# A change to a kernel

A Trainium2 kernel in raw Bass. Each change is traced through the code before it is run; then its result is given, and at the end why.

## The inputs

From the reference program:

~~~python
D_MODEL = 1024
BATCH = 1
SEQ = 512
DEPTH = 2
N_MIXERS = 4
EXPAND = 2
D_INNER = EXPAND * D_MODEL
NORM_EPS = 1e-6
ROPE_THETA = 10000.0
Q_BLOCK = 128
A_HEADS = 16
A_HEAD_DIM = D_INNER // A_HEADS
A_IDX_HEADS = 16
A_IDX_DIM = 64
A_TOPK_MAX = 256
A_SPLITS = (A_HEADS * A_HEAD_DIM, A_HEAD_DIM, A_HEAD_DIM, A_IDX_HEADS * A_IDX_DIM, A_IDX_DIM, A_IDX_HEADS, D_INNER)
B_HEADS = 16
B_HEAD_DIM = D_INNER // B_HEADS
B_CONFIGS = ((128, 1), (512, 4), (2048, 16))
C_HEADS = 8
C_QK_DIM = D_MODEL // C_HEADS
C_V_DIM = D_INNER // C_HEADS
C_CHUNK = 128
C_SPLITS = (C_HEADS * C_QK_DIM, C_HEADS * C_QK_DIM, D_INNER, D_INNER)
D_HEADS = 16
D_K_DIM = D_INNER // D_HEADS
D_V_DIM = D_INNER // D_HEADS
D_CHUNK = 64
kernel_name = "hybrid_dsa_dilated_retnet_hgrn2_trunk"
_drawn_inputs = setup_inputs
def setup_inputs(seed: int = 0) -> dict:
    key = jax.random.key(seed)
    ks = jax.random.split(key, 13)
    a_cols = sum(A_SPLITS)
    c_cols = sum(C_SPLITS)
    na, nb_, nc, nd = (_n_layers_of(m) for m in range(N_MIXERS))
    def w(k, shape, fan_in):
        return jax.random.normal(k, shape, jnp.float32) * (fan_in ** -0.5)
    return {
        "x": jax.random.normal(ks[0], (BATCH, SEQ, D_MODEL), jnp.float32),
        "norm_g": 1.0 + 0.02 * jax.random.normal(ks[1], (DEPTH, D_MODEL), jnp.float32),
        "final_g": 1.0 + 0.02 * jax.random.normal(ks[2], (D_MODEL,), jnp.float32),
        "a_w_in": w(ks[3], (na, D_MODEL, a_cols), D_MODEL),
        "a_w_out": w(ks[4], (na, D_INNER, D_MODEL), D_INNER),
        "b_w_in": w(ks[5], (nb_, D_MODEL, 4 * D_INNER), D_MODEL),
        "b_w_out": w(ks[6], (nb_, D_INNER, D_MODEL), D_INNER),
        "c_w_in": w(ks[7], (nc, D_MODEL, c_cols), D_MODEL),
        "c_w_out": w(ks[8], (nc, D_INNER, D_MODEL), D_INNER),
        "d_w_in": w(ks[9], (nd, D_MODEL, 4 * D_INNER), D_MODEL),
        "d_w_out": w(ks[10], (nd, D_INNER, D_MODEL), D_INNER),
        "hgrn_lb_logits": 0.5 * jax.random.normal(ks[11], (DEPTH, D_INNER), jnp.float32),
    }
def setup_inputs(seed=0):
    import zlib
    import numpy as np
    out = dict(_drawn_inputs(seed))
    spreads = {}
    factors = {'norm_g': 4.63, 'final_g': 2.786}
    for name, (base, spread) in spreads.items():
        noise = np.random.default_rng([zlib.crc32(name.encode()), seed]).standard_normal(out[name].shape)
        drawn = base * np.exp(spread * noise) if base else spread * noise
        out[name] = __import__('jax').numpy.asarray(drawn.astype(out[name].dtype))
    for name, factor in factors.items():
        out[name] = (out[name] * factor).astype(out[name].dtype)
    return out
~~~

## The kernel

This version passes the check below. Parts that the changes do not touch are left out, as marked.

~~~python
from contextlib import ExitStack
import numpy as np
import concourse.bass as bass
from concourse import mybir
F32 = mybir.dt.float32
F32R = mybir.dt.float32r
ALU = mybir.AluOpType
ACT = mybir.ActivationFunctionType
P = 128
D_MODEL, SEQ, D_INNER = 1024, 512, 2048
KT = D_MODEL // P
QB = SEQ // P
HEADS, HEAD_DIM = 16, 128
IDX_HEADS, IDX_DIM = 16, 64
# ... lines 15 to 22 left out
OFF = [P * i * (i + 1) // 2 for i in range(QB)]
COLS = P * QB * (QB + 1) // 2
T_OFF = [0, SEQ, SEQ + 3 * P, SEQ + 5 * P]
LATE_GATES = 2
# ... lines 27 to 30 left out
G_IQ = [1, 2, 3, 6, 7, 8, 9, 10]
G_V, G_K = 5, 11
G_Z = [4] + list(range(12, 12 + EARLY_GATES - 2))
G_Q = [G_Z[-1] + 1] + list(range(G_Z[-1] + 3, G_Z[-1] + 2 + HEADS + LATE_GATES))
G_Z += [G_Q[0] + 1] + G_Q[HEADS:]
G_OUT = [G_Q[-1] + 1, 0]
G_B = G_OUT[0] + HEADS
G_OUT[1] = G_B + 4 * HEADS
TILES = G_OUT[1] + HEADS
SLOTS = 4
AHEAD = 3
N_B = G_OUT[0]
PROJECTIONS = N_B + 4 * HEADS
# ... lines 44 to 51 stand in the diff
assert TOP_K == P == 8 * HEADS and T_OFF[-1] + P == COLS
ALL = slice(0, SEQ)
CHOOSING = slice(TOP_K, SEQ)
M_ORDER = (0, 1, 2, 3, 4, 6, 7, 5)
ENDING = 3
FEATURES = D_MODEL // 2
S_BANK, T_BANK = 2, 5
# ... lines 59 to 67 left out
GROUPS = (((0, 1, 0, 1),), ((0, 2, 1, 3),), ((0, 2, 2, 3), (2, 1, 7, 1)), ((0, 2, 3, 3), (2, 2, 8, 1)))
def turned_before(n):
# ... lines 70 to 78 stand in the diff
            return ctx.enter_context(nc.sbuf_tensor(name, shape, dt))
        def sem(name):
            return ctx.enter_context(nc.semaphore(name))
        ps = ctx.enter_context(nc.psum_tensor("ps", [P, 8, SEQ], F32))
        w_raw = sb("w_raw", [P, 2, D_MODEL])
        w_hi = sb("w_hi", [P, SLOTS, D_MODEL], F32R)
        w_lo = sb("w_lo", [P, SLOTS, D_MODEL], F32R)
# ... lines 86 to 105 stand in the diff
        v_lo = sb("v_lo", [P, SEQ], F32R)
        bias_a = sb("bias_a", [P, COLS])
# ... lines 108 to 110 left out
        v_f = probs[:, 0:SEQ]
        iwT = v_f[0:IDX_HEADS, :]
# ... lines 113 to 118 stand in the diff
        o_hi = sb("o_hi", [P, 2, SEQ], F32R)
        o_lo = sb("o_lo", [P, 2, SEQ], F32R)
        o_his = [o_hi[:, 0, :], o_hi[:, 1, :], k_hi, v_hi[:, :]]
# ... lines 122 to 127 stand in the diff
        h_turned = [score[:, 0:SEQ]] + [h[:, m - 1, :] for m in range(1, KT)]
        gain_rows = table[:, 2:4, :]
# ... lines 130 to 134 left out
        inv_turned = sb("inv_turned", [P, QB])
# ... lines 136 to 142 left out
        last_high, last_low = last_both[:, 0:P], last_both[:, P:2 * P]
# ... lines 144 to 153 left out
        w_hi_ready, w_lo_ready, early_lo_ready, tile_done = (
            sem("w_hi_ready"), sem("w_lo_ready"), sem("early_lo_ready"), sem("tile_done"))
# ... lines 156 to 159 left out
        tables_scaled = sem("tables_scaled")
# ... lines 161 to 165 left out
        silu_ready, eps_ready = sem("silu_ready"), sem("eps_ready")
        h_rows_ready, gain_rows_landed = sem("h_rows_ready"), sem("gain_rows_landed")
        root_bias_ready, rows_gained, last_gained = sem("root_bias_ready"), sem("rows_gained"), sem("last_gained")
        rows_scaled, last_scaled = sem("rows_scaled"), sem("last_scaled")
        bank_read = {b: sem(f"bank_read{b}") for b in (0, 1, 3, 4, 6, 7)}
# ... lines 171 to 177 left out
        v_turned, v_hi_ready, v_lo_ready = sem("v_turned"), sem("v_hi_ready"), sem("v_lo_ready")
# ... lines 179 to 183 left out
        probs_turned, pT_hi_ready, pT_lo_ready, o_done, gated_ready = (
            sem("probs_turned"), sem("pT_hi_ready"), sem("pT_lo_ready"), sem("o_done"), sem("gated_ready"))
        o_lo_ready, o_hi_ready, y_done, residual_ready = (
# ... lines 187 to 198 stand in the diff
        def hi_count(g):
# ... lines 200 to 205 stand in the diff
            else:
                eng.wait_ge(w_lo_ready, lo_count(g))
        block = ctx.enter_context(nc.Block())
        @block.sync
        def _(sp):
# ... lines 211 to 237 left out
            sp.dma_start(bias_a[:, 0:P], causal_bias).then_inc(causal_landed, 16)
            load_tile(5)
            sp.dma_start(table[:, 0:2, :], rope_tables[:, 0:2, :]).then_inc(table_landed, 16)
# ... lines 241 to 248 stand in the diff
                sp.dma_start(out[at // 2, at % 2], out_parts[:, at, :]).then_inc(out_stored, 16)
            sp.wait_ge(last_scaled, 1)
            sp.dma_start(out[QB - 1, 1], last_part).then_inc(out_stored, 16)
            sp.wait_ge(out_stored, 16 * KT)
        @block.tensor
        def _(pe):
# ... lines 255 to 260 left out
            def spread(bank, diagonals):
                pe.wait_ge(diagonal_ready, diagonals)
                pe.wait_ge(ones_r_ready, 1)
                pe.matmul(ps[:, bank, :], ones_r[:, :], diag_hi, start=True, stop=False)
                pe.matmul(ps[:, bank, :], ones_r[:, :], diag_lo, start=False, stop=True).then_inc(spread_done, 1)
# ... lines 266 to 275 stand in the diff
                n = n_of(g)
                if 0 in part:
                    if TURN[n]:
                        pe.wait_ge(bank_read[BANK[n]], TURN[n])
                    wait_for_tile(pe, g)
                for at in part:
# ... lines 282 to 307 stand in the diff
                for i in range(1, QB):
                    last = pe.transpose(ps[:, T_BANK, (i - 1) * IDX_HEADS:i * IDX_HEADS],
# ... lines 310 to 357 left out
            def last_key_block(n, high, low):
                cols = slice(T_OFF[QB - 1], COLS)
# ... lines 360 to 395 stand in the diff
                blk = slice(m * P, (m + 1) * P)
# ... lines 397 to 442 left out
            def head_a(hd):
                query, attend, finish = hd < HEADS + LATE_GATES, 2 <= hd < HEADS + 2, 3 <= hd < HEADS + 3
                last = hd == HEADS + LATE_GATES - 1
                if attend:
                    scores(hd - 2, q_hi[:, hd % 2, :], q_lo[:, hd % 2, :], R_Q + hd - 2)
# ... lines 448 to 454 stand in the diff
                    project(G_Q[hd + 1], range(0, LEAD))
# ... lines 456 to 458 left out
                    turn_probs(hd - 2)
# ... lines 460 to 485 stand in the diff
                    rows_block(t, m, t == 0, False)
            def last_head():
# ... lines 488 to 497 left out
                for bank in (6, 7):
# ... lines 499 to 505 stand in the diff
                for t in range(2):
                    rows_block(t, T_BANK, t == 0, False).then_inc(tile_done, 1)
# ... lines 508 to 582 left out
        @block.scalar
# ... lines 584 to 592 stand in the diff
            def norm():
                for at, m in enumerate(M_ORDER):
# ... lines 595 to 642 left out
            def relu(t):
                for s in range(2):
                    for kk, i in enumerate((3, 2, 1)):
                        act.wait_ge(idx_done, 6 * t + 3 * s + kk + 1)
                        bank = ps[:, (S_BANK, T_BANK)[s] + i - 1, 0:(i + 1) * P]
                        act.activation(bank, bank, ACT.Relu).then_inc(rel_ready, 1)
# ... lines 649 to 669 stand in the diff
                if by_vector:
# ... lines 671 to 673 left out
                for i in range(QB):
                    act.wait_ge(scores_read, n * QB + i + 1)
                    cols = slice(OFF[i], OFF[i] + (i + 1) * P)
# ... lines 677 to 688 left out
            def turned_hi(n):
                act.wait_ge(blocks_turned, turned_before(n)[1] + 1)
                act.wait_ge(o_done, n)
                for part in (slice(0, CUT), slice(CUT, COLS)):
# ... lines 693 to 698 stand in the diff
                    act.wait_ge(tile_done, G_OUT[layer] + (t - 2 if t < 4 else t - 3))
                act.activation(o_his[t % 4], gated[:, t, :], ACT.Copy).then_inc(o_hi_ready, 1)
            def head_a(hd):
                attend, rope = 2 <= hd < HEADS + 2, 1 <= hd < HEADS + 1
# ... lines 703 to 713 left out
                if hd > HEADS:
                    z = hd - LATE_GATES - 1
                    silu(z, z, G_Z[z])
# ... lines 717 to 753 stand in the diff
                    if t < HEADS - 2:
                        split_o(layer, t + 2)
# ... lines 756 to 824 left out
            act.preload_act_table(ACT.Exp)
            for hd in range(2, HEADS + 3):
# ... lines 827 to 834 stand in the diff
            for hd in range(HEADS):
# ... lines 836 to 839 left out
        def _(dve):
            def norm():
                for at, m in enumerate(M_ORDER):
# ... lines 843 to 847 left out
                    if at:
                        dve.wait_ge(u_hi_ready, KT + at)
# ... lines 850 to 866 stand in the diff
                dve.wait_ge(y_done, KT - 1 + at + 1)
# ... lines 868 to 925 left out
            def scale_values(g):
                n = n_of(g)
                dve.wait_ge(tile_done, g + 1)
# ... lines 929 to 935 stand in the diff
            def first_rope():
                n, half = n_of(G_B), P // 2
# ... lines 938 to 948 left out
            def key_rope():
# ... lines 950 to 958 left out
                dve.tensor_tensor(rotated[:, R_K % 2, :], by_cos[:, :], by_sin[:, :],
                                  ALU.add).then_inc(rotated_ready, 1)
# ... lines 961 to 967 stand in the diff
                                      ALU.mult).then_inc(sin_ready, 1)
                dve.wait_ge(sin_ready, 2 * past + 2)
                dve.tensor_tensor(ps[:, BANK[n], :], ps[:, BANK[n], :], scaled[:, 0, :], ALU.mult).then_inc(cos_ready, 1)
                dve.wait_ge(cos_ready, past + 1)
                dve.wait_ge(rope_lo_ready, r - 1)
                dve.tensor_tensor(rotated[:, r % 2, :], ps[:, BANK[n], :], by_sin[:, :],
                                  ALU.add).then_inc(bank_read[BANK[n]], 1)
# ... lines 975 to 1056 left out
            def probs_lo(n):
                for b, (at, end) in enumerate(((0, T_OFF[1]), (T_OFF[1], T_OFF[2]), (T_OFF[2], COLS))):
                    dve.wait_ge(pT_hi_ready, turned_before(n)[0] * 3 + b + 1)
                    dve.tensor_tensor(pT_lo[:, at:end], ps[:, T_BANK + b, 0:end - at],
                                      pT_hi[:, at:end].bitcast(F32), ALU.subtract).then_inc(pT_lo_ready, 1)
            def v_part():
# ... lines 1063 to 1092 stand in the diff
                                  ALU.subtract).then_inc(o_lo_ready, 1)
            def head_a(hd):
# ... lines 1095 to 1108 left out
                    gate(hd - 3, hd - 3)
# ... lines 1110 to 1133 stand in the diff
                    invert(n + 1)
# ... lines 1135 to 1248 left out
        def _(pool):
            def split_w(g, moved=0):
# ... lines 1251 to 1257 stand in the diff
                    pool.wait_ge(squares_ready, at + 1)
# ... lines 1259 to 1303 left out
            def head_a(hd):
                attend, rope = 2 <= hd < HEADS + 2, 1 <= hd < HEADS + 1
# ... lines 1306 to 1308 left out
                    normalise(hd - 2)
# ... lines 1310 to 1328 stand in the diff
                    if G_OUT[layer] + t + 2 < TILES:
# ... lines 1330 to 1362 left out
            for hd in range(HEADS + 3):
# ... lines 1364 to 1371 stand in the diff
            gain_parts()
# ... lines 1373 to 1388 left out
    return tables.astype(np.float32), dilated, causal, np.eye(P, dtype=np.float32)
def tiles_of(w):
    n = w.shape[1] // P
    return w.reshape(KT, P, n, P).transpose(2, 1, 0, 3).reshape(n, P, D_MODEL)
def kernel(**inputs):
    from concourse import bacc
    from concourse.bass_utils import run_bass_kernel_spmd
    a_in, b_in = np.asarray(inputs["a_w_in"])[0], np.asarray(inputs["b_w_in"])[0]
    ends = np.cumsum([D_INNER, HEAD_DIM, HEAD_DIM, IDX_HEADS * IDX_DIM, IDX_DIM, IDX_HEADS])
    aq, ak, av, aiq, aik, aiw, az = np.split(a_in, ends, axis=1)
    first = np.zeros((D_MODEL, P), a_in.dtype)
    first[:, 0:IDX_DIM], first[:, IDX_DIM:IDX_DIM + IDX_HEADS] = aik, aiw
    weights = np.empty((TILES, P, D_MODEL), a_in.dtype)
    weights[G_IK], weights[G_V], weights[G_K] = tiles_of(first)[0], tiles_of(av)[0], tiles_of(ak)[0]
# ... lines 1403 to 1411 stand in the diff
    last_gains = np.broadcast_to(np.asarray(inputs["final_g"]).reshape(1, 2, SEQ), (P, 2, SEQ))
# ... lines 1413 to 1427 left out
~~~

## The check

Each version is built for the chip and then run in the instruction-level simulator with its race detector on. The run must end, and the outputs must be finite and agree with the reference within bounds. A version can fail by a data race, a semaphore race, a deadlock, NaN or inf, wrong values, a read of memory that it has not written, or a refusal by the build. The simulator fills memory that was never written with NaN and refuses most reads of bytes that still belong to an earlier tile. The race detector takes semaphore waits and drains, with what follows from them, as order. Queue order serves between TensorE's matmuls and transposes, except in the row-tile case below; on another engine it does not order a compute instruction's write after an earlier compute instruction's read, whatever the distance. It also counts as data races, when nothing orders them, two engines on one PSUM bank and 32-partition quadrant, reads included; two matmuls from different row tiles of one tiling mode into one bank and quadrant; and two Pool instructions in which different Q7 cores both read or both write the same 16 partitions, the cores being counted from each operand's start partition. A wait on an engine's compute instruction covers its earlier compute instructions. Most reads of SBUF or PSUM bytes last written under another tensor's name are refused, padding included.

## Change 1, to the kernel above

~~~diff
--- before.py
+++ after.py
@@ -44,8 +44,58 @@
 BANK = [n % 2 for n in range(PROJECTIONS)]
 BANK[2:6] = [3, 0, 4, 1]
 BANK[N_B:] = [(0, 1, 6, 7)[i % 4] for i in range(4 * HEADS)]
-assert (G_B + 2) % SLOTS + 1 < SLOTS
 TURN = [BANK[:n].count(BANK[n]) for n in range(PROJECTIONS)]
+GROUP = 4
+GROUPS_OF_HEADS = HEADS // GROUP
+QUARTERS = 4
+HALF = D_MODEL // 2
+def second_tiles():
+    order = [("q", 0), ("k", 0), ("v", 0, 0), ("v", 0, 1)]
+    for p in range(GROUPS_OF_HEADS):
+        h = GROUP * p
+        order += [("v", p, 2), ("v", p, 3), ("q", h + 1), ("k", h + 1), ("q", h + 2), ("k", h + 2), ("z", h), ("z", h + 1),
+                  ("z", h + 2), ("z", h + 3), ("q", h + 3), ("k", h + 3)]
+        if p < GROUPS_OF_HEADS - 1:
+            order += [("v", p + 1, 0), ("v", p + 1, 1), ("q", h + GROUP), ("k", h + GROUP)]
+    return {name: G_B + i for i, name in enumerate(order)}
+def second_ends():
+    ends = []
+    for p in range(GROUPS_OF_HEADS):
+        h = GROUP * p
+        ends += [("q", h), ("k", h), ("q", h + 1), ("k", h + 1)] + [("v", p, i) for i in range(QUARTERS)]
+        ends += [("q", h + 2), ("k", h + 2), ("z", h), ("z", h + 1), ("q", h + 3), ("k", h + 3), ("z", h + 2), ("z", h + 3)]
+    return {name: G_B + 1 + i for i, name in enumerate(ends)}
+def second_uses():
+    uses = []
+    for p in range(GROUPS_OF_HEADS):
+        h = GROUP * p
+        uses += [("q", h), ("k", h), ("block", p, 0), ("block", p, 1), ("q", h + 1), ("k", h + 1), ("block", p, 2),
+                 ("block", p, 3), ("q", h + 2), ("k", h + 2), ("z", h), ("z", h + 1), ("q", h + 3), ("k", h + 3),
+                 ("z", h + 2), ("z", h + 3)]
+    return {name: N_B + i for i, name in enumerate(uses)}
+G_OF, ENDS, USES = second_tiles(), second_ends(), second_uses()
+NAME_OF = {g: name for name, g in G_OF.items()}
+OUT_SLOT, SPARE_SLOT, TABLE_SLOT = SLOTS, SLOTS + 1, SLOTS + 2
+def second_slots():
+    slots, before = {}, {}
+    holder = {i: max(g for g in range(G_B) if g % SLOTS == i) for i in range(SLOTS)}
+    holder |= {OUT_SLOT: G_B - 1, SPARE_SLOT: G_B - 1, TABLE_SLOT: G_B - 1}
+    third, fourth = (G_B + 2) % SLOTS, (G_B + 3) % SLOTS
+    for name, g in G_OF.items():
+        p, place = (name[1], name[2]) if name[0] == "v" else divmod(name[1], GROUP)
+        if name[0] in "vz":
+            slot = (OUT_SLOT, SPARE_SLOT if p < GROUPS_OF_HEADS - 1 else TABLE_SLOT, third, fourth)[place]
+        else:
+            slot = (G_B + "qk".index(name[0])) % SLOTS
+        slots[g], before[g], holder[slot] = slot, holder[slot], g
+    for g in range(G_OUT[1], TILES):
+        slots[g], before[g], holder[g % SLOTS] = g % SLOTS, holder[g % SLOTS], g
+    return slots, before
+SLOT_OF, HELD_BY = second_slots()
+def done_at(g):
+    return ENDS[NAME_OF[g]] if g in NAME_OF else g + 1
+H_GAP = {2: 2, 3: 3, 4: 4, 6: 7, 7: 8, 8: 9, 10: 12, 11: 13, 12: 14}
+H_END = {0: (0, 1), 4: (5, 6), 8: (10, 11), 12: (15,)}
 R_IQ, R_K = 1, 1 + IDX_TILES
 R_Q = R_K + 1
 R_B = R_Q + HEADS
@@ -70,9 +120,9 @@
     by_vector = sum(x in VECTOR_HEADS for x in range(n))
     return n - by_vector, by_vector
 def last_bank(n):
-    return T_BANK + 2 if n < HEADS else BANK[n_of(G_B + 1)]
+    return T_BANK + 2 if n < HEADS else BANK[USES[("k", 0)]]
 def n_of(g):
-    return g if g < G_OUT[0] else g - HEADS
+    return g if g < G_OUT[0] else USES[NAME_OF[g]]
 def build(nc, xT, x_rows, last_gains, weights, rope_tables, dilated_bias, causal_bias, ident_in, out):
     with ExitStack() as ctx:
         def sb(name, shape, dt=F32):
@@ -86,20 +136,22 @@
         h = sb("h", [P, KT, SEQ])
         u_hi = sb("u_hi", [P, KT, SEQ], F32R)
         u_lo = sb("u_lo", [P, KT, SEQ], F32R)
+        square_at = nc.sbuf_base
         square_sum = sb("square_sum", [P, SEQ])
         rstd = sb("rstd", [P, SEQ])
         ones = sb("ones", [P, P])
         ones_r = sb("ones_r", [P, P], F32R)
         ident = sb("ident", [P, P])
+        table_at = nc.sbuf_base
         table = sb("table", [P, 4, SEQ])
         scaled = sb("scaled", [P, 2, SEQ])
+        cos_at = nc.sbuf_base
         by_cos = sb("by_cos", [P, SEQ])
         by_sin = sb("by_sin", [P, SEQ])
         rotated = sb("rotated", [P, 2, SEQ])
         q_hi = sb("q_hi", [P, 2, SEQ], F32R)
         q_lo = sb("q_lo", [P, 2, SEQ], F32R)
         first_head, second_head = q_hi, q_lo
-        pair_hi, pair_lo = q_hi, q_lo
         k_both = sb("k_both", [P, 2, SEQ], F32R)
         k_hi, k_lo = k_both[:, 0, :], k_both[:, 1, :]
         v_hi = sb("v_hi", [P, SEQ], F32R)
@@ -113,6 +165,7 @@
         pT_both = sb("pT_both", [P, 2, COLS], F32R)
         pT_hi, pT_lo = pT_both[:, 0, :], pT_both[:, 1, :]
         z_f = sb("z_f", [P, SEQ])
+        gated_at = nc.sbuf_base
         gated = sb("gated", [P, HEADS, SEQ])
         square = gated[:, 0:KT, :]
         rows = gated[:, 6:6 + 2 * QB, :]
@@ -122,6 +175,18 @@
         o_los = [o_lo[:, 0, :], o_lo[:, 1, :], k_lo, v_lo[:, :]]
         ik = sb("ik", [P, 2, SEQ], F32R)
         score = sb("score", [P, COLS - P])
+        def over(name, at, size):
+            return nc.alloc_sbuf_tensor_at(name, [P, size], F32R, offset=at)
+        row = 4 * SEQ
+        fourth_hi, fourth_lo = over("fourth_hi", square_at, SEQ), over("fourth_lo", cos_at, SEQ)
+        value_hi = [q_hi[:, 0, :], q_hi[:, 1, :], ik[:, 0, :], fourth_hi[:, :]]
+        value_lo = [q_lo[:, 0, :], q_lo[:, 1, :], ik[:, 1, :], fourth_lo[:, :]]
+        spare_hi, spare_lo = over("spare_hi", gated_at + 12 * row, D_MODEL), over("spare_lo", gated_at + 14 * row, D_MODEL)
+        late_hi, late_lo = over("late_hi", table_at, D_MODEL), over("late_lo", table_at + 2 * row, D_MODEL)
+        his = [w_hi[:, i, :] for i in range(SLOTS)]
+        his += [o_hi[:, :, :].rearrange("p a b -> p (a b)"), spare_hi[:, :], late_hi[:, :]]
+        los = [w_lo[:, i, :] for i in range(SLOTS)]
+        los += [o_lo[:, :, :].rearrange("p a b -> p (a b)"), spare_lo[:, :], late_lo[:, :]]
         left = neg_s[:, 0:COLS - P]
         turned = bias_a
         ordered = neg_s
@@ -187,12 +252,14 @@
             sem("o_lo_ready"), sem("o_hi_ready"), sem("y_done"), sem("residual_ready"))
         last_read, high_added, low_parts_added = sem("last_read"), sem("high_added"), sem("low_parts_added")
         out_stored = sem("out_stored")
+        values_done, first_values_ready, row_multiplied = (
+            sem("values_done"), sem("first_values_ready"), sem("row_multiplied"))
         third_raw = neg_s[:, 0:D_MODEL]
         def rotated_at(r):
             if r <= R_IQ or r in (R_K, R_B):
                 return rotated_ready, {R_K: R_IQ + 2, R_B: R_IQ + 3}.get(r, r + 1)
-            of = (r - R_B) // 2 * 4 + (r - R_B) % 2
-            n = n_of(G_IQ[r - R_IQ] if r < R_K else G_Q[r - R_Q] if r < R_B else G_B + of)
+            head, part = divmod(r - R_B, 2)
+            n = n_of(G_IQ[r - R_IQ] if r < R_K else G_Q[r - R_Q] if r < R_B else G_OF[("qk"[part], head)])
             return bank_read[BANK[n]], TURN[n] + 1
         def landed(g):
             return 16 * (g // 2 + (g % 2 or g < 2))
@@ -200,6 +267,8 @@
             return g + 3
         def lo_count(g):
             return g - 2
+        def slot_of(g):
+            return SLOT_OF[g] if g >= G_B else g % SLOTS
         def wait_for_tile(eng, g):
             if g < 3:
                 eng.wait_ge(early_lo_ready, 3 + g)
@@ -241,8 +310,8 @@
             sp.dma_start(bias_b[:, :], dilated_bias).then_inc(bias_landed, 16)
             for g in range(6, TILES):
                 load_tile(g)
-                if g == G_B + 8:
-                    sp.wait_ge(tables_scaled, 4)
+                if g == G_OUT[1] + 3:
+                    sp.wait_ge(tile_done, ENDS[("z", HEADS - 3)])
                     sp.dma_start(gain_rows, last_gains).then_inc(gain_rows_landed, 16)
             for at in range(KT - 2):
                 sp.wait_ge(rows_scaled, at + 1)
@@ -266,10 +335,10 @@
             def step(g, at, tokens=ALL):
                 k = M_ORDER[at]
                 blk = slice(k * P, (k + 1) * P)
-                out = ps[:, BANK[n_of(g)], tokens]
-                pe.matmul(out, w_hi[:, g % SLOTS, blk], u_hi[:, k, tokens], start=(at == 0), stop=False)
-                pe.matmul(out, w_hi[:, g % SLOTS, blk], u_lo[:, k, tokens], start=False, stop=False)
-                last = pe.matmul(out, w_lo[:, g % SLOTS, blk], u_hi[:, k, tokens], start=False, stop=(at == KT - 1))
+                out, high, low = ps[:, BANK[n_of(g)], tokens], his[slot_of(g)][:, blk], los[slot_of(g)][:, blk]
+                pe.matmul(out, high, u_hi[:, k, tokens], start=(at == 0), stop=False)
+                pe.matmul(out, high, u_lo[:, k, tokens], start=False, stop=False)
+                last = pe.matmul(out, low, u_hi[:, k, tokens], start=False, stop=(at == KT - 1))
                 if at == KT - 1:
                     last.then_inc(tile_done, 1)
             def project(g, part=range(KT), tokens=ALL, u_after=None):
@@ -282,26 +351,33 @@
                     if u_after is not None:
                         pe.wait_ge(u_lo_ready, u_after + at + 1)
                     step(g, at, tokens)
-            def values(g, blocks=range(QB), part=range(KT)):
-                n, slot = n_of(g), g % SLOTS
+            def values(p, quarter, blocks, halves=range(2)):
+                g = G_OF[("v", p, quarter)]
+                if 0 in halves:
+                    wait_for_tile(pe, g)
                 for j in blocks:
-                    tokens = slice(j * P, (j + 1) * P)
-                    bank = BANK[n + j // 2]
-                    out = ps[:, bank, j % 2 * 2 * P:(j % 2 + 1) * 2 * P].rearrange("p (a b) -> p a b", b=P)
-                    if j % 2 == 0 and 0 in part:
-                        if TURN[n + j // 2]:
-                            pe.wait_ge(bank_read[bank], TURN[n + j // 2])
-                        wait_for_tile(pe, g)
-                        wait_for_tile(pe, g + 1)
-                    for at in part:
-                        k = M_ORDER[at]
-                        blk = slice(k * P, (k + 1) * P)
-                        high, low = w_hi[:, slot:slot + 2, blk], w_lo[:, slot:slot + 2, blk]
-                        pe.matmul(out, u_hi[:, k, tokens], high, start=(j % 2 == 0 and at == 0), stop=False)
+                    n, tokens = USES[("block", p, j)], slice(j * P, (j + 1) * P)
+                    out = ps[:, BANK[n], :]
+                    if quarter == 0 and 0 in halves:
+                        pe.wait_ge(bank_read[BANK[n]], TURN[n])
+                    for half in halves:
+                        at, cols = 2 * quarter + half, slice(half * HALF, (half + 1) * HALF)
+                        k, high, low = M_ORDER[at], his[slot_of(g)][:, cols], los[slot_of(g)][:, cols]
+                        pe.matmul(out, u_hi[:, k, tokens], high, start=(at == 0), stop=False)
                         pe.matmul(out, u_hi[:, k, tokens], low, start=False, stop=False)
-                        last = pe.matmul(out, u_lo[:, k, tokens], high, start=False, stop=(j % 2 == 1 and at == KT - 1))
-                        if j == QB - 1 and at == KT - 1:
-                            last.then_inc(tile_done, 2)
+                        last = pe.matmul(out, u_lo[:, k, tokens], high, start=False, stop=(at == KT - 1))
+                return last
+            def first_values(p):
+                for quarter in range(QUARTERS):
+                    last = values(p, quarter, (0, 1))
+                last.then_inc(values_done, 1)
+            def last_values(p):
+                values(p, 0, (2, 3)).then_inc(tile_done, 1)
+                values(p, 1, (2, 3)).then_inc(tile_done, 1)
+                values(p, 2, (2,))
+                values(p, 3, (2,)).then_inc(values_done, 1)
+                values(p, 2, (3,)).then_inc(tile_done, 1)
+                values(p, 3, (3,)).then_inc(tile_done, 1)
             def turn_iw():
                 pe.wait_ge(iwT_ready, 1)
                 pe.wait_ge(ident_landed, 16)
@@ -360,36 +436,46 @@
                 out = ps[:, last_bank(n), 0:2 * P]
                 pe.matmul(out, high, pT_both[:, :, cols], start=True, stop=False)
                 return pe.matmul(out[:, 0:P], low, pT_hi[:, cols], start=False, stop=True)
-            def output_of_pair(n):
+            def output_of_group(n):
                 pe.wait_ge(gated_ready, n)
-                pair, head = divmod(n - HEADS, 2)
-                for x in (n_of(G_B + 8 * pair + 2), n_of(G_B + 8 * pair + 3)):
-                    pe.wait_ge(bank_read[BANK[x]], TURN[x] + 1)
+                p, head = divmod(n - HEADS, GROUP)
+                cols_of = slice(head * P, (head + 1) * P)
                 number = turned_before(n)[1]
                 for j in range(QB - 1):
+                    if head == 0:
+                        x = USES[("block", p, j)]
+                        pe.wait_ge(bank_read[BANK[x]], TURN[x] + 1)
                     pe.wait_ge(turned_lo_ready, 2 * number + (1 if T_OFF[j] < CUT else 2))
                     out = ps[:, T_BANK, j * P:SEQ]
-                    vs, cols = slice(j * P, (j + 1) * P), slice(T_OFF[j], T_OFF[j] + SEQ - j * P)
-                    high, low = pair_hi[:, head, vs], pair_lo[:, head, vs]
+                    cols = slice(T_OFF[j], T_OFF[j] + SEQ - j * P)
+                    high, low = value_hi[j][:, cols_of], value_lo[j][:, cols_of]
                     pe.matmul(out, high, pT_hi[:, cols], start=(j == 0), stop=False)
                     pe.matmul(out, high, pT_lo[:, cols], start=False, stop=False)
                     pe.matmul(out, low, pT_hi[:, cols], start=False, stop=(j == QB - 2))
-                x = n_of(G_B + 4 * (n - HEADS + 1) + 1)
+                x = USES[("k", n - HEADS + 1)]
                 pe.wait_ge(bank_read[BANK[x]], TURN[x] + 1)
-                vs = slice((QB - 1) * P, SEQ)
-                last_key_block(n, pair_hi[:, head, vs], pair_lo[:, head, vs]).then_inc(o_done, 1)
-            def output(n, high, low):
+                if head == 0:
+                    pe.wait_ge(first_values_ready, p + 1)
+                elif head == 1:
+                    x = USES[("block", p, QB - 1)]
+                    pe.wait_ge(bank_read[BANK[x]], TURN[x] + 1)
+                last_key_block(n, value_hi[QB - 1][:, cols_of], value_lo[QB - 1][:, cols_of]).then_inc(o_done, 1)
+            def output(n):
                 for j in range(QB):
                     pe.wait_ge(pT_lo_ready, turned_before(n)[0] * 3 + min(j, 2) + 1)
                     out = ps[:, T_BANK, j * P:SEQ]
                     vs, cols = slice(j * P, (j + 1) * P), slice(T_OFF[j], T_OFF[j] + SEQ - j * P)
+                    high, low = v_hi[:, vs], v_lo[:, vs]
+                    if n >= HEADS:
+                        cols_of = slice((n - HEADS) % GROUP * P, ((n - HEADS) % GROUP + 1) * P)
+                        high, low = value_hi[j][:, cols_of], value_lo[j][:, cols_of]
                     if n < HEADS and j == QB - 1:
-                        last = last_key_block(n, high[:, vs], low[:, vs])
+                        last = last_key_block(n, high, low)
                         continue
                     final = j == (QB - 2 if n < HEADS else QB - 1)
-                    pe.matmul(out, high[:, vs], pT_hi[:, cols], start=(j == 0), stop=False)
-                    pe.matmul(out, high[:, vs], pT_lo[:, cols], start=False, stop=False)
-                    last = pe.matmul(out, low[:, vs], pT_hi[:, cols], start=False, stop=final)
+                    pe.matmul(out, high, pT_hi[:, cols], start=(j == 0), stop=False)
+                    pe.matmul(out, high, pT_lo[:, cols], start=False, stop=False)
+                    last = pe.matmul(out, low, pT_hi[:, cols], start=False, stop=final)
                 last.then_inc(o_done, 1)
             def out_block(t, m, first, final):
                 g = G_OUT[0] + t
@@ -448,7 +534,7 @@
                 if query:
                     project(G_Q[hd], range(LEAD if hd > 2 else 0, KT // 2))
                 if finish:
-                    output(hd - 3, v_hi, v_lo)
+                    output(hd - 3)
                 if query:
                     project(G_Q[hd], range(KT // 2, KT))
                 if hd >= 2 and query and not last:
@@ -460,26 +546,34 @@
                 if last:
                     begin_first(FILL_BEHIND)
             def first_head_b():
-                project(G_B, u_after=KT)
-                project(G_B + 1, range(0, 6))
+                key = G_OF[("k", 0)]
+                project(G_OF[("q", 0)], u_after=KT)
+                project(key, range(0, 6))
                 sum_squares()
-                project(G_B + 1, range(6, KT))
-                values(G_B + 2, range(1), range(0, 4))
+                project(key, range(6, KT))
+                values(0, 0, (0, 1), range(1))
                 spread(SPREAD_BANK, 2 * QB)
-                values(G_B + 2, range(1), range(4, KT))
-                values(G_B + 2, range(1, QB))
+                values(0, 0, (0, 1), range(1, 2))
+                for quarter in range(1, QUARTERS):
+                    last = values(0, quarter, (0, 1))
+                last.then_inc(values_done, 1)
             def head_b(hd):
-                n, tile = HEADS + hd - 1, G_B + 4 * hd
+                n, (p, place) = HEADS + hd - 1, divmod(hd, GROUP)
                 scores(n, v_hi, v_lo, R_B + 2 * hd - 1)
-                project(tile)
+                project(G_OF[("q", hd)])
                 pe.wait_ge(last_read, n)
-                project(tile + 1)
-                if hd % 2:
-                    project(tile + 2)
-                    project(tile + 3)
+                project(G_OF[("k", hd)])
+                if place == 0:
+                    first_values(p)
+                elif place == 1:
+                    last_values(p)
+                elif place == 2:
+                    project(G_OF[("z", hd - 2)])
+                    project(G_OF[("z", hd - 1)])
                 else:
-                    values(tile + 2)
-                output_of_pair(n)
+                    project(G_OF[("z", hd - 1)])
+                    project(G_OF[("z", hd)])
+                output_of_group(n)
             def begin_blocks(t, blocks):
                 wait_for_head(1, t)
                 for m in blocks:
@@ -499,7 +593,7 @@
                     pe.wait_ge(bank_read[bank], BANK.count(bank))
                 turn_probs(n)
                 begin_blocks(2, FREE_BLOCKS)
-                output(n, pair_hi[:, 1, :], pair_lo[:, 1, :])
+                output(n)
                 for t in range(2):
                     begin_blocks(t, (6, 7))
                 pe.wait_ge(gated_ready, 2 * HEADS)
@@ -584,9 +678,11 @@
         def _(act):
             def split_w(g):
                 act.wait_ge(w_landed[g % 2], landed(g))
-                if g >= SLOTS:
+                if g >= G_B:
+                    act.wait_ge(tile_done, done_at(HELD_BY[g]))
+                elif g >= SLOTS:
                     act.wait_ge(tile_done, g - SLOTS + 1)
-                act.activation(w_hi[:, g % SLOTS, :], w_raw[:, g % 2, :], ACT.Copy).then_inc(w_hi_ready, 1)
+                act.activation(his[slot_of(g)], w_raw[:, g % 2, :], ACT.Copy).then_inc(w_hi_ready, 1)
             def split_u(layer, m):
                 act.activation(u_hi[:, m, :], h[:, m, :], ACT.Copy,
                                scale=gain[:, layer * KT + m:layer * KT + m + 1]).then_inc(u_hi_ready, 1)
@@ -649,21 +745,20 @@
             def v_part():
                 act.wait_ge(v_turned, 1)
                 act.activation(v_hi[:, :], ps[:, T_BANK + 1, :], ACT.Copy).then_inc(v_hi_ready, 1)
-            def pair_high(pair):
-                g = G_B + 8 * pair + 2
-                act.wait_ge(tile_done, g + 2)
-                act.wait_ge(o_done, HEADS + 2 * pair)
+            def high_values(p, j, cols=ALL):
+                act.activation(value_hi[j][:, cols], ps[:, BANK[USES[("block", p, j)]], cols], ACT.Copy,
+                               scale=inv_turned[:, j:j + 1]).then_inc(v_hi_ready, 1)
+            def first_high_values(p):
+                act.wait_ge(values_done, 2 * p + 1)
+                act.wait_ge(o_done, HEADS + GROUP * p)
                 act.wait_ge(inv_turned_ready, 2)
-                for j in range(QB):
-                    cols = slice(j % 2 * 2 * P, (j % 2 + 1) * 2 * P)
-                    last = act.activation(pair_hi[:, :, j * P:(j + 1) * P],
-                                          ps[:, BANK[n_of(g) + j // 2], cols].rearrange("p (a b) -> p a b", b=P),
-                                          ACT.Copy, scale=inv_turned[:, j:j + 1])
-                    if j % 2:
-                        last.then_inc(v_hi_ready, 1)
+                high_values(p, 0)
+                high_values(p, 1)
             def silu(z, row, g):
                 n = n_of(g)
                 act.wait_ge(bank_read[BANK[n]], TURN[n] + 1)
+                if row % GROUP == GROUP - 1 and g >= G_B:
+                    act.wait_ge(row_multiplied, row // GROUP + 1)
                 act.activation(gated[:, row, :], z_f[:, :], ACT.Silu).then_inc(silu_ready, 1)
             def exps(n):
                 by_tensor, by_vector = turned_before(n)
@@ -693,6 +788,10 @@
                     act.activation(pT_hi[:, part], turned[:, part], ACT.Copy).then_inc(turned_hi_ready, 1)
             def split_o(layer, t):
                 act.wait_ge(gated_ready, layer * HEADS + t + 1)
+                if layer and t == 0:
+                    act.wait_ge(tile_done, ENDS[("z", HEADS - GROUP)])
+                if layer and t % GROUP == 0:
+                    act.wait_ge(row_multiplied, t // GROUP + 1)
                 if layer and t == 2:
                     act.wait_ge(scores_done, 2 * HEADS * 3)
                 elif t >= 2:
@@ -717,37 +816,48 @@
                 if attend:
                     probs_hi(hd - 2)
             def head_b(hd):
-                n, tile, r = HEADS + hd - 1, G_B + 4 * hd, R_B + 2 * hd
+                n, r, (p, place) = HEADS + hd - 1, R_B + 2 * hd, divmod(hd, GROUP)
+                first = G_B + 4 + 4 * hd
+                gating, ending = place >= 2, hd == HEADS - 1
                 if hd:
                     exps(n)
-                    if hd % 2:
-                        pair_high(hd // 2)
-                    if hd == HEADS - 1:
-                        split_o(1, 0)
-                        split_o(1, 1)
-                    split_w(tile + 2)
-                    split_w(tile + 3)
+                    if place == 1:
+                        first_high_values(p)
+                if ending:
+                    split_o(1, 0)
+                    split_o(1, 1)
+                else:
+                    split_w(first)
+                    split_w(first + 1)
+                if hd:
                     turned_hi(n)
                 rope_hi(r, v_hi[:, :])
-                split_w(tile + 4)
-                if hd % 2:
+                split_w(first if ending else first + 2)
+                if gating:
                     act.preload_act_table(ACT.Silu)
+                if place == 1:
+                    act.wait_ge(values_done, 2 * p + 2)
+                    high_values(p, 2)
                 rope_hi(r + 1, k_hi)
-                split_w(tile + 5)
-                if hd % 2:
-                    silu(n, hd - 1, tile + 2)
+                split_w(first + 1 if ending else first + 3)
+                z = hd - 2 if place == 2 else hd - 1
+                if gating:
+                    silu(HEADS + z, z, G_OF[("z", z)])
+                if place == 1:
+                    act.wait_ge(tile_done, ENDS[("v", p, QUARTERS - 1)])
+                    high_values(p, 3, slice(0, P))
+                    high_values(p, 3, slice(P, SEQ))
                 if hd:
                     read_last(n)
-                if hd < HEADS - 1:
-                    if hd % 2:
-                        silu(n + 1, hd, tile + 3)
-                        act.preload_act_table(ACT.Exp)
-                else:
+                if gating and not ending:
+                    silu(HEADS + z + 1, z + 1, G_OF[("z", z + 1)])
                     act.preload_act_table(ACT.Exp)
-                    split_w(tile + 6)
+                if ending:
+                    act.preload_act_table(ACT.Exp)
+                    split_w(first + 2)
                     exps(n + 1)
                     split_o(1, 2)
-                    silu(n + 1, hd, tile + 3)
+                    silu(n + 1, hd, G_OF[("z", hd)])
                     probs_hi(n + 1)
             def out_projections(layer):
                 for t in range(layer, HEADS):
@@ -827,8 +937,8 @@
                 head_a(hd)
             out_projections(0)
             norm()
-            split_w(G_B + 2)
-            split_w(G_B + 3)
+            split_w(G_OF[("v", 0, 0)])
+            split_w(G_OF[("v", 0, 1)])
             act.wait_ge(sum_done, 1)
             root(root_turned[:, :], ps[:, S_BANK, 0:QB])
             act.preload_act_table(ACT.Exp)
@@ -850,17 +960,19 @@
                         u_part(1, at - 1)
                 dve.wait_ge(u_hi_ready, 2 * KT)
                 u_part(1, KT - 1)
-            def turn_h(m):
+            def turn_h(part):
+                m, second = divmod(part, 2)
                 dve.wait_ge(squares_ready, KT)
                 dve.wait_ge(u_lo_ready, 2 * KT)
                 if m:
                     dve.wait_ge(h_rows_ready, m)
                 source, target = (t.rearrange("p (b c) -> p b c", c=P) for t in (h[:, m, :], h_turned[m]))
-                for rows_at in range(0, P, 32):
+                for rows_at in (2 * 32, 3 * 32) if second else (0, 32):
                     for cols_at in range(0, P, 32):
                         last = dve.transpose(target[cols_at:cols_at + 32, :, rows_at:rows_at + 32],
                                              source[rows_at:rows_at + 32, :, cols_at:cols_at + 32])
-                last.then_inc(h_rows_ready, 1)
+                if second:
+                    last.then_inc(h_rows_ready, 1)
             def last_residual(at):
                 i, f = divmod(at, 2)
                 bank, tokens = M_ORDER[at], slice(i * P, (i + 1) * P)
@@ -929,7 +1041,7 @@
                 dve.tensor_tensor(v_f[:, :], ps[:, BANK[n], :], rstd[:, :], ALU.mult).then_inc(bank_read[BANK[n]], 1)
             def scale_gate(z, g):
                 n = n_of(g)
-                dve.wait_ge(tile_done, g + 1)
+                dve.wait_ge(tile_done, done_at(g))
                 if z:
                     dve.wait_ge(silu_ready, z)
                 dve.tensor_tensor(z_f[:, :], ps[:, BANK[n], :], rstd[:, :], ALU.mult).then_inc(bank_read[BANK[n]], 1)
@@ -961,7 +1073,7 @@
             def rope(r, g):
                 n, half = n_of(g), P // 2
                 past = r - R_IQ - 1 - (r > R_K) - (r > R_B)
-                dve.wait_ge(tile_done, g + 1)
+                dve.wait_ge(tile_done, done_at(g))
                 dve.wait_ge(*rotated_at(r - 1))
                 for out, other in ((slice(0, half), slice(half, P)), (slice(half, P), slice(0, half))):
                     dve.tensor_tensor(by_sin[out, :], ps[other, BANK[n], :], scaled[other, 1, :],
@@ -1063,30 +1175,30 @@
                 dve.wait_ge(v_hi_ready, 1)
                 dve.tensor_tensor(v_lo[:, :], ps[:, T_BANK + 1, :], v_hi[:, :].bitcast(F32),
                                   ALU.subtract).then_inc(v_lo_ready, 1)
-            def pair_low(pair):
-                n = n_of(G_B + 8 * pair + 2)
-                for j in range(QB):
-                    bank, cols, blk = BANK[n + j // 2], slice(j % 2 * 2 * P, (j % 2 + 1) * 2 * P), slice(j * P, (j + 1) * P)
-                    if j % 2 == 0:
-                        dve.wait_ge(v_hi_ready, 1 + 2 * pair + j // 2 + 1)
-                    last = dve.scalar_tensor_tensor(out=pair_lo[:, :, blk],
-                                                    in0=ps[:, bank, cols].rearrange("p (a b) -> p a b", b=P),
-                                                    scalar=inv_turned[:, j:j + 1], in1=pair_hi[:, :, blk].bitcast(F32),
-                                                    op0=ALU.mult, op1=ALU.subtract)
-                    if j % 2:
-                        last.then_inc(bank_read[bank], 1)
+            def low_values(p, j, ready, cols=ALL):
+                n = USES[("block", p, j)]
+                dve.wait_ge(v_hi_ready, 1 + 5 * p + j + 1 + (cols.start > 0))
+                return dve.scalar_tensor_tensor(out=value_lo[j][:, cols], in0=ps[:, BANK[n], cols],
+                                                scalar=inv_turned[:, j:j + 1], in1=value_hi[j][:, cols].bitcast(F32),
+                                                op0=ALU.mult, op1=ALU.subtract).then_inc(ready or bank_read[BANK[n]], 1)
+            def add_last(n):
+                dve.wait_ge(last_read, n + 1)
+                end = ps[:, T_BANK, (QB - 1) * P:SEQ]
+                dve.tensor_tensor(end, end, last_high, ALU.add).then_inc(high_added, 1)
+                dve.wait_ge(high_added, n + 1)
+                dve.tensor_tensor(end, end, last_low, ALU.add).then_inc(low_parts_added, 1)
+                dve.wait_ge(low_parts_added, n + 1)
             def gate(n, row):
                 dve.wait_ge(o_done, n + 1)
                 if n < 2 * HEADS - 1:
-                    dve.wait_ge(last_read, n + 1)
-                    end = ps[:, T_BANK, (QB - 1) * P:SEQ]
-                    dve.tensor_tensor(end, end, last_high, ALU.add).then_inc(high_added, 1)
-                    dve.wait_ge(high_added, n + 1)
-                    dve.tensor_tensor(end, end, last_low, ALU.add).then_inc(low_parts_added, 1)
-                    dve.wait_ge(low_parts_added, n + 1)
+                    add_last(n)
                 dve.wait_ge(silu_ready, n + 1)
                 dve.tensor_tensor(gated[:, row, :], ps[:, T_BANK, :], gated[:, row, :],
                                   ALU.mult).then_inc(gated_ready, 1)
+            def keep_output(n, row):
+                dve.wait_ge(o_done, n + 1)
+                add_last(n)
+                dve.tensor_copy(gated[:, row, :], ps[:, T_BANK, :]).then_inc(gated_ready, 1)
             def split_o(layer, t):
                 dve.wait_ge(o_hi_ready, layer * HEADS + t + 1)
                 dve.tensor_tensor(o_los[t % 4], gated[:, t, :], o_his[t % 4].bitcast(F32),
@@ -1110,24 +1222,33 @@
                 if attend:
                     probs_lo(hd - 2)
             def head_b(hd):
-                n, tile, r = HEADS + hd - 1, G_B + 4 * hd, R_B + 2 * hd
+                n, r, (p, place) = HEADS + hd - 1, R_B + 2 * hd, divmod(hd, GROUP)
                 if hd:
                     mask_scores(n, bias_b, lambda i: SEQ - (i + 1) * P)
                     invert(n)
-                    if hd % 2:
-                        pair_low(hd // 2)
+                    if place == 1:
+                        low_values(p, 0, None)
+                        low_values(p, 1, None)
                     if hd == HEADS - 1:
                         split_o(1, 0)
                         split_o(1, 1)
+                    if hd in H_GAP:
+                        turn_h(H_GAP[hd])
                     turn_blocks(n)
-                    rope(r, tile)
-                rope(r + 1, tile + 1)
-                if hd % 2 == 0:
-                    turn_h(hd // 2)
-                if hd % 2:
-                    scale_gate(n, tile + 2)
-                    scale_gate(n + 1, tile + 3)
-                if hd:
+                    rope(r, G_OF[("q", hd)])
+                rope(r + 1, G_OF[("k", hd)])
+                for part in H_END.get(hd, ()):
+                    turn_h(part)
+                if place == 1:
+                    low_values(p, 2, None)
+                    low_values(p, 3, first_values_ready, slice(0, P))
+                    low_values(p, 3, None, slice(P, SEQ))
+                    keep_output(n, GROUP * p + GROUP - 1)
+                if place >= 2:
+                    z = hd - 2 if place == 2 else hd - 1
+                    scale_gate(HEADS + z, G_OF[("z", z)])
+                    scale_gate(HEADS + z + 1, G_OF[("z", z + 1)])
+                if hd and place != 1:
                     gate(n, hd - 1)
                 if hd == HEADS - 1:
                     mask_scores(n + 1, bias_b, lambda i: SEQ - (i + 1) * P)
@@ -1251,7 +1372,7 @@
                 if moved:
                     pool.wait_ge(rope_lo_ready, moved)
                 pool.wait_ge(w_hi_ready, hi_count(g))
-                pool.tensor_tensor(w_lo[:, g % SLOTS, :], w_raw[:, g % 2, :], w_hi[:, g % SLOTS, :].bitcast(F32),
+                pool.tensor_tensor(los[slot_of(g)], w_raw[:, g % 2, :], his[slot_of(g)].bitcast(F32),
                                    ALU.subtract).then_inc(w_lo_ready, 1)
             def add_all_squares():
                 for at in range(1, KT):
@@ -1310,19 +1431,30 @@
                 if rope:
                     slot = (hd - 1) % 2
                     rope_lo(R_Q + hd - 1, q_hi[:, slot, :], q_lo[:, slot, :])
+            def multiply_row(p):
+                row, kept = GROUP * p, GROUP * p + GROUP - 1
+                pool.wait_ge(silu_ready, HEADS + row + 1)
+                pool.wait_ge(gated_ready, HEADS + row + 1)
+                pool.tensor_tensor(gated[:, row, :], gated[:, row, :], gated[:, kept, :],
+                                   ALU.mult).then_inc(row_multiplied, 1)
             def head_b(hd):
-                n, tile, r = HEADS + hd - 1, G_B + 4 * hd, R_B + 2 * hd
+                n, r, (p, place) = HEADS + hd - 1, R_B + 2 * hd, divmod(hd, GROUP)
+                first, ending = G_B + 4 + 4 * hd, hd == HEADS - 1
                 if hd:
                     order(n)
-                    split_w(tile + 2)
-                    split_w(tile + 3)
+                if place == GROUP - 1:
+                    multiply_row(p)
+                if not ending:
+                    split_w(first)
+                    split_w(first + 1)
+                if hd:
                     turned_lo(n)
                 rope_lo(r, v_hi[:, :], v_lo[:, :])
-                split_w(tile + 4)
+                split_w(first if ending else first + 2)
                 rope_lo(r + 1, k_hi, k_lo)
-                split_w(tile + 5)
-                if hd == HEADS - 1:
-                    split_w(tile + 6)
+                split_w(first + 1 if ending else first + 3)
+                if ending:
+                    split_w(first + 2)
                     normalise(n + 1)
             def out_projections(layer):
                 for t in range(layer, HEADS):
@@ -1364,8 +1496,8 @@
                 head_a(hd)
             out_projections(0)
             add_all_squares()
-            split_w(G_B + 2)
-            split_w(G_B + 3)
+            split_w(G_OF[("v", 0, 0)])
+            split_w(G_OF[("v", 0, 1)])
             for hd in range(HEADS):
                 head_b(hd)
             out_projections(1)
@@ -1403,9 +1535,15 @@
     weights[G_IQ], weights[G_Z] = tiles_of(aiq), tiles_of(az)
     weights[G_Q[:HEADS]] = tiles_of(aq)
     weights[G_OUT[0]:G_OUT[0] + HEADS] = np.asarray(inputs["a_w_out"])[0].reshape(HEADS, P, D_MODEL)
-    bq, bk, bv, bz = tiles_of(b_in).reshape(4, HEADS // 2, 2, P, D_MODEL)
-    pairs = [bq[:, 0], bk[:, 0], bv[:, 0], bv[:, 1], bq[:, 1], bk[:, 1], bz[:, 0], bz[:, 1]]
-    weights[G_B:G_B + 4 * HEADS] = np.stack(pairs, 1).reshape(4 * HEADS, P, D_MODEL)
+    bq, bk, _, bz = tiles_of(b_in).reshape(4, HEADS, P, D_MODEL)
+    for head in range(HEADS):
+        weights[G_OF[("q", head)]], weights[G_OF[("k", head)]] = bq[head], bk[head]
+        weights[G_OF[("z", head)]] = bz[head]
+    bv = b_in[:, 2 * D_INNER:3 * D_INNER].reshape(KT, P, GROUPS_OF_HEADS, HALF)
+    for p in range(GROUPS_OF_HEADS):
+        for quarter in range(QUARTERS):
+            parts = bv[list(M_ORDER[2 * quarter:2 * quarter + 2]), :, p]
+            weights[G_OF[("v", p, quarter)]] = parts.transpose(1, 0, 2).reshape(P, D_MODEL)
     weights[G_OUT[1]:G_OUT[1] + HEADS] = np.asarray(inputs["b_w_out"])[0].reshape(HEADS, P, D_MODEL)
     weights[G_IK][:, G_AT:G_AT + 2 * KT] = np.asarray(inputs["norm_g"]).reshape(2, KT, P).transpose(2, 0, 1).reshape(
         P, 2 * KT)
~~~

### Trace

1. The hunks, in order.
- Constants: `G_OF`, `ENDS`, `USES`, `SLOT_OF`, `HELD_BY`, `H_GAP`, `H_END`; slots 4, 5, 6 are added.
- `last_bank`, `n_of` go through `USES`.
- New float32r names by `alloc_sbuf_tensor_at`: `fourth_hi` over `square_sum`, `fourth_lo` over `by_cos`, `spare_hi/lo` over `gated` rows 12 to 15, `late_hi/lo` over `table`; slot 4 is `o_hi/o_lo`.
- Semaphores `values_done`, `first_values_ready`, `row_multiplied`.
- Sync: the `gain_rows` load moves to `g == G_OUT[1] + 3`.
- TensorE: `values`, `first_values`, `last_values`, `output_of_group`, `output`, `head_b`.
- ScalarE: `split_w`, `high_values`, `silu`, `split_o`, `head_b`.
- VectorE: `turn_h` in halves, `low_values`, `keep_output`, `head_b`.
- Pool: `multiply_row`, `split_w`, `head_b`. Host: new weight layout.

2. Numbers, with B for `G_B`. Tiles: q0 B, k0 B+1, v00 B+2, v01 B+3, v02 B+4, v03 B+5, q1 B+6, k1 B+7, q2 B+8, k2 B+9, z0..z3 B+10..13, q3 B+14, k3 B+15, v10 B+16, v11 B+17, q4 B+18, k4 B+19; 64 in all. Head `hd` splits B+4+4hd to B+7+4hd. `ENDS` in group 0: q0 B+1, k0 B+2, q1 B+3, k1 B+4, v B+5..8, q2 B+9, k2 B+10, z0 B+11, z1 B+12, q3 B+13, k3 B+14, z2 B+15, z3 B+16. TensorE increments `tile_done` in that order; `first_values` increments only `values_done`. Banks by `USES`: q0 0, k0 1, blocks 0 and 1 in 6, 7; q1 0, k1 1, blocks 2 and 3 in 6, 7; then q, k in 0, 1 and z in 6, 7. VectorE increments `bank_read[6]` for block 0, block 2, z0, z2, which matches `TURN`.

3. Can a split wait on a tile whose end needs that split? Head 0 splits v02, v03 (held by layer-0 tiles), q1 (B+1) and k1 (B+2). `first_head_b` ends q0 and k0 before `values(0, 2, ...)` asks for v02. Head 1: q2 waits B+3 and k2 waits B+4, both given by TensorE early in `head_b(1)`; z0 on slot 4 waits B+5, z1 on slot 5 waits B+6. These come from `last_values`, behind `bank_read[6]`, which `low_values(0, 0)` gives after `first_high_values`, issued before those splits. Head 2: z2, z3 wait B+7, B+8; q3, k3 wait B+9, B+10. Head 3: v10 waits B+11, v11 B+12, q4 B+13. Head 4: v12, v13 wait B+15, B+16. No cycle appears.

4. `v_hi_ready` counts 1 from `v_part`, then five a group: `1 + 5 * p + j + 1 + (cols.start > 0)` gives 2, 3, 4, 5, 6 for p = 0 and 7 to 11 for p = 1. For block 3, is bank 7 touched by both engines at once? ScalarE issues `high_values(p, 3, slice(0, P))` (count 5) and directly after it `high_values(p, 3, slice(P, SEQ))` (count 6), which reads `ps[:, 7, 128:512]`. VectorE's `low_values(p, 3, first_values_ready, slice(0, P))` waits only for count 5 and reads `ps[:, 7, 0:128]`. Its earlier wait, in `low_values(p, 2)`, is count 4. The calls before it in `head_b` are `rope(r + 1, ...)` and `turn_h`; their printed waits are on `tile_done`, `rotated_at`, `rope_lo_ready`, and concern rope r and earlier, which ScalarE handles before these copies. So nothing printed orders the count-6 read with the VectorE read. The Trainium skill, "PSUM — Partial Sum Buffer", states that two engines on one bank and quadrant collide even when both read and the columns are disjoint. This is a data race in head 1, unless something stops the run sooner.

5. Slot 5, `spare_hi/lo`: bytes of `gated` rows 12 to 15. The first write is ScalarE's `split_w(G_OF[("v", 0, 1)])` after `norm()`, waiting `tile_done` at `done_at(B - 1)` = B, which follows all `split_o(0, t)` reads through the out projections. Rows 12 and 13 also belong to `rows = gated[:, 6:6 + 2 * QB, :]`; its users are left out. The last spare user is z9, ended before `keep_output(n, 15)` in head 13 and `silu` rows 12, 13 in head 14, all written under `gated` before they are read.

6. `fourth_lo` lies over `by_cos`. The printed rope uses `by_sin` and PSUM only; `key_rope` reads `by_cos` in layer 0, and the body of `first_rope` is left out. `fourth_hi` lies over `square_sum`, summed before head 0; its write in head 1 follows `tile_done` at B+8, after `sum_squares()` on TensorE. Both are written under their own names before TensorE reads them.

7. Slot 6, `late_hi/lo`, covers all four rows of `table`. Tile ("v", 3, 1) is split in head 11, waiting `done_at(B - 1)`; rope reads `scaled`, not `table`. Tile z13 reuses the slot, and the `gain_rows` DMA waits `ENDS[("z", 13)]`, the last matmul read of `late_lo`. The removed wait `tables_scaled >= 4` is replaced through that chain; the scaling lines are left out.

8. Row handling, p = 0. `keep_output(16, 3)` copies head 0's output to row 3 and raises `gated_ready` to 17. In head 2 `silu(16, 0, z0)` writes row 0, `silu(17, 1, z1)` row 1, and `gate(17, 1)` waits `silu_ready` 18. In head 3 `multiply_row(0)` waits `silu_ready` 17 and `gated_ready` 17; `silu(19, 3, z3)` overwrites row 3 only after `row_multiplied` 1. `gate(19, 3)` in head 4 waits 20. In head 15 `split_o(1, 0)` waits `ENDS[("z", 12)]`, freeing slot 4, and `row_multiplied` 1. The counts agree.

9. Overwriting values for the next group. `first_high_values(1)` in head 5 waits `o_done` 20, the output of head 3, issued in TensorE's head 4; head 4's output (n = 20) belongs to group 1 and waits `bank_read` of blocks 0 to 2 and `first_values_ready` 2. Blocks 2 and 3 follow on ScalarE after the same wait. `low_values` inherits it through `v_hi_ready`. Heads 2 and 3 of a group rely on earlier TensorE waits, which stand.

10. Accumulation: each block has a whole bank, `start=(at == 0)`, 512 columns, moving operand `[128, 512]`. `last_bank` is bank 1, reused after `bank_read` of key head n-15. `turn_h` parts 0 to 15 each occur once, in rising order, and `h_rows_ready` rises on odd parts, so the wait on `m` is met.

11. Weighing. No printed line gives a deadlock or a stale name; the aliasing allocations use float32r writes and reads under one name. The bank-7 conflict of step 4 lacks an ordering wait on every schedule, since count 5 releases VectorE exactly as ScalarE begins the second read of the same bank. The open points in steps 5 to 7 rest on lines left out and rank below it. The version should fail by a data race on PSUM bank 7 in head 1 of the second layer.

Verdict before the run: it fails with a data race (chance of passing: 10 in 100).

### Result

The version failed with a data race.

~~~text
PsumBankConflict: PSUM bank conflict (core 0): DVE READ(ps) and the earlier Activation READ(ps) both use PSUM bank 7, partitions 0-31, and nothing orders them: the earlier instruction is Activation instruction #363 and engine DVE is only synchronized with Activation instructions through #362.
Prior Instruction I-6359 : ACT Activation out=[dt.float32r@fourth_hi_49_set+128:[[512, 128], [1, 384]]] in=[dt.float32@ps_set+3712:[[4096, 128], [1, 384]], 0, dt.float32@inv_turned_set+3:[[4, 128], [1, 1]], 0] func=ActivationFunctionType.Copy  update:S[v_hi_ready]++1
Current Instruction I-8406 : DVE TensorScalarPtr wait:S[v_hi_ready]>=5 out=[dt.float32r@fourth_lo_50_set:[[512, 128], [1, 128]]] in=[dt.float32@ps_set+3584:[[4096, 128], [1, 128]], dt.float32@inv_turned_set+3:[[4, 128], [1, 1]], dt.float32@fourth_hi_49_set:[[512, 128], [1, 128]]] op0=AluOpType.mult reverse0=False op1=AluOpType.subtract reverse1=False apply_transpose=False is_tensor_scalar_addr=False is_scalar_tensor_tensor=True is_tensor_tensor_scan=False negate_second_output=False  update:S[first_values_ready]++1
~~~

## Trying a fix

Step 4 of the trace found this fault. ACT #363, the columns 128:512 copy of block 3, is count 6; DVE's `v_hi_ready>=5` covers only #362, while both read bank 7. The repair here makes both block-3 calls of `low_values` wait for count 6.

~~~diff
--- before.py
+++ after.py
@@ -1178,5 +1178,5 @@
             def low_values(p, j, ready, cols=ALL):
                 n = USES[("block", p, j)]
-                dve.wait_ge(v_hi_ready, 1 + 5 * p + j + 1 + (cols.start > 0))
+                dve.wait_ge(v_hi_ready, 1 + 5 * p + j + 1 + (j == QB - 1))
                 return dve.scalar_tensor_tensor(out=value_lo[j][:, cols], in0=ps[:, BANK[n], cols],
                                                 scalar=inv_turned[:, j:j + 1], in1=value_hi[j][:, cols].bitcast(F32),
~~~

Blocks 0 to 2 keep counts 2, 3, 4; both parts of block 3 now wait for 6, and for 11 in group 1, so ScalarE has left bank 7 before VectorE reads it. No cycle arises: ScalarE's second copy waits for nothing from VectorE. `first_values_ready` and `bank_read[7]` keep their counts. The risk is a later fault that this one hid, in the aliased slots or in lines left out; the printed waits there look complete. Chance of passing: 72 in 100.

The patched version passed the check.

The run confirms that the `v_hi_ready` wait was the fault and that nothing else fails the check; the patched version was not run on a chip. The patch cures the fault. The second copy carries no wait of its own, but the `tile_done` wait ahead of it on ScalarE reaches VectorE's `low_values(p, 0)` and `low_values(p, 1)` through TensorE's `bank_read` waits; both stand before the new wait on VectorE, so this dependence closes no cycle. The patch gives up the overlap of VectorE's first block-3 piece with ScalarE's second copy, so no printed wait of VectorE uses count 5 any longer, and the split in ScalarE's `head_b` could be merged if the counts follow.

## Why change 1 failed

The deciding rule is in the message, and the Trainium skill, "PSUM — Partial Sum Buffer", agrees: two engines on one bank and quadrant collide even as two readers of disjoint columns. Before the change, `pair_high` raised `v_hi_ready` only after a bank's last copy (`if j % 2`), and `pair_low` waited for that. On a chip the fault shows where the reads overlap in time: that page reports status 1004 and wrong read data.

The trace in hindsight. The forecast was right, and step 4 decided it.

Step 4 is false in an aside: `H_GAP` and `H_END` have no key 1, so head 1 calls no `turn_h`, whose printed waits are in any case on `squares_ready`, `u_lo_ready` and `h_rows_ready`, and `rope` also waits on `sin_ready` and `cos_ready`. None of these waits is on ScalarE's count-6 copy, so the finding stands. Step 2 is loose for head 15, which splits three tiles, to `first + 2`. Step 6 is false in "uses `by_sin` and PSUM only": the printed `rope` also reads `scaled` and writes `rotated`, though not `by_cos`, which was the point there.

Steps 5, 6 and 7 rested on left-out lines (users of `rows`, `first_rope`, the table scaling). The patched version keeps those overlays, so the simulator's check accepts them; that settles nothing about the chip. The trace named no second fault, and the run showed none.

To carry over. When one engine's read of a PSUM bank is split into pieces so that another engine can start early, check that each access of the second engine to that bank and quadrant is ordered with every piece, either because it waits for the count of the last piece or because the later pieces wait for it: disjoint columns and read against read do not make a shared bank and quadrant safe.
